# A change to a kernel

A Trainium2 kernel in raw Bass. Each change is traced through the code before it is run; then its result is given, and at the end why.

## The inputs

From the reference program:

~~~python
D_MODEL = 1024
BATCH = 1
SEQ = 256
DEPTH = 1
CHUNK = 64
GLA_HEADS = 4
GLA_DK = 64
GLA_DV = 128
GLA_GATE_RANK = 16
GLA_TAU = 16.0
ATT_HEADS = 8
ATT_DH = 64
IDX_HEADS = 8
IDX_DH = 32
TOPK_MAX = 256
Q_BLOCK = CHUNK
REL_BUCKETS = 32
REL_MAX_DIST = 128
N_GROUPS = 4
EXPERTS_PER_GROUP = 8
N_EXPERTS = N_GROUPS * EXPERTS_PER_GROUP
EXPERT_TOPK = 2
D_EXPERT = 128
EPS = 1e-6
GLA_QK_W = GLA_HEADS * GLA_DK
GLA_V_W = GLA_HEADS * GLA_DV
ATT_W = ATT_HEADS * ATT_DH
IDX_Q_W = IDX_HEADS * IDX_DH
SPLITS = (GLA_QK_W, GLA_QK_W, GLA_V_W, GLA_V_W, GLA_GATE_RANK, ATT_W, ATT_W, ATT_W, IDX_Q_W, IDX_DH, IDX_HEADS, D_MODEL, D_MODEL)
D_IN = 2 * GLA_QK_W + 2 * GLA_V_W + GLA_GATE_RANK + 3 * ATT_W + IDX_Q_W + IDX_DH + IDX_HEADS + 2 * D_MODEL
DEPTH_2 = 2
N_A_LAYERS = DEPTH_2 // 2
N_B_LAYERS = DEPTH_2 - N_A_LAYERS
D_FF = 2816
D_RNN = 1344
N_LRU_BLOCKS = 16
LRU_BLOCK = D_RNN // N_LRU_BLOCKS
CONV_WIDTH = 4
LRU_C = 8.0
N_HEADS = 16
HEAD_DIM = 64
Q_BLOCK_2 = 128
def setup_inputs(seed=0):
    out = dict(first_inputs(seed))
    for name, value in second_inputs(seed + 1).items():
        if name != "x":
            out[name + "_2"] = value
    return out
def setup_inputs(seed=0):
    import zlib
    import numpy as np
    out = dict(_drawn_inputs(seed))
    spreads = {}
    factors = {'g_gla': 4.161,
     'g_q': 8.0,
     'g_k': 8.0,
     'b_re': 8.0,
     'rg_b_a_2': 21.656,
     'rg_b_x_2': 8.0,
     'rel_bias': 3.267,
     'b_rg': 6.391,
     'ffn1_post_g_2': 2.727,
     'ffn2_post_g_2': 3.395,
     'kv_norm_g_2': 2.914}
    for name, (base, spread) in spreads.items():
        noise = np.random.default_rng([zlib.crc32(name.encode()), seed]).standard_normal(out[name].shape)
        drawn = base * np.exp(spread * noise) if base else spread * noise
        out[name] = jnp.asarray(drawn.astype(out[name].dtype))
    for name, factor in factors.items():
        out[name] = (out[name] * factor).astype(out[name].dtype)
    return out
~~~

## The kernel

This version passes the check below. Parts that the changes do not touch are left out, as marked.

~~~python
from contextlib import ExitStack
import numpy as np
import concourse.bass as bass
from concourse import mybir
F32 = mybir.dt.float32
F32R = mybir.dt.float32r
I32 = mybir.dt.int32
ALU = mybir.AluOpType
ACT = mybir.ActivationFunctionType
AX_X = mybir.AxisListType.X
P = 128
D = 1024
T = 256
NT = T // P
KT = D // P
CH = 64
EPS = 1e-6
RING = 6
PIECE = 1024
WID = 512
C_QA, C_KA, C_VA, C_RA, C_AL = 0, 256, 512, 1024, 1536
C_QB, C_KB, C_VB, C_QI, C_KI, C_WI, C_GA = 1552, 2064, 2576, 3088, 3344, 3376, 3384
MIXW = C_GA
D_IN = C_GA + 2 * D
E_N = 32
FF = 2816
FT = FF // P
RNN = 1344
NB, BW = 16, 84
RB, RN, RG = 112, 3, 4
BAND = ((0, 168), (0, 336), (112, 336))
BAND_AT = (0, 168, 448)
# ... lines 33 to 47 left out
        lo, hi = CONST[name]
# ... lines 49 to 61 left out
    for at in (0, 32, 64, 96):
# ... lines 63 to 84 left out
class Plan:
# ... lines 86 to 94 left out
    def step(self, i):
        return 2 if i + 1 < len(self.real) and not self.real[i + 1] else 1
def ffn_flags(n):
    return [True, True, False] + [True] * (3 * n - 2)
PLAN = Plan()
# ... lines 100 to 116 left out
RG_CHUNKS = [(RNN * z + c * WID, min(WID, RNN - c * WID)) for z in (1, 0) for c in range(3)]
HID0 = {"moe": 0, "ffn0": E_N, "ffn1": E_N + FT, "ffn2": E_N + 2 * FT, "ffn3": E_N + 3 * FT}
# ... lines 119 to 121 left out
def two_blocks(nc, A, consts, out):
    with ExitStack() as ctx:
# ... lines 124 to 127 left out
        def over(name, cols, dt, home, at, parts=P):
# ... lines 129 to 131 left out
        ps = ctx.enter_context(nc.psum_tensor("ps", [P, 8, 512], F32))
        raw = sb("raw", [RING, PIECE])
        w_hi = sb("w_hi", [RING, PIECE], F32R)
        w_lo = sb("w_lo", [RING, PIECE], F32R)
        x_res = sb("x_res", [NT, D])
        diag = sb("diag", [NT, P])
        rb = sb("rb", [T])
        xT_both = sb("xT_both", [2, KT, T], F32R)
        xT_hi, xT_lo = xT_both[:, 0], xT_both[:, 1]
        hid_hi = sb("hid_hi", [2, T], F32R)
        hid_lo = sb("hid_lo", [2, T], F32R)
        hid_sil = sb("hid_sil", [4, T])
        hid, sil = hid_sil[:, 0:2, :], hid_sil[:, 2:4, :]
# ... lines 145 to 156 left out
        lo_done = sem("lo_done")
        used = sem("used")
# ... lines 159 to 166 left out
        norm_rb = sem("norm_rb")
        norm_tr = sem("norm_tr")
        gate_scaled = sem("gate_scaled")
# ... lines 170 to 172 left out
        norm_hi = sem("norm_hi")
        xT_ready = sem("xT_ready")
        silu_done = sem("silu_done")
        hid_mul = sem("hid_mul")
        hid_scl = sem("hid_scl")
        hid_cmb = sem("hid_cmb")
        hid_hi_ok = sem("hid_hi_ok")
        hid_ready = sem("hid_ready")
# ... lines 181 to 189 left out
        def sig(name):
            if name not in names:
                names[name] = sem(name)
            return names[name]
        def C(name, rows=P):
            lo, hi = CONST[name]
            return con[0:rows, lo:hi]
        ident = C("ident")
        def ar(at, n, parts=P):
            return arena[0:parts, at:at + n]
        small_at = [0]
        def sm(n):
            at = small_at[0]
# ... lines 203 to 209 left out
        S_BR = sm(36)
        S_SSQ = sm(2)
        S_RSTD = sm(2)
        S_SQRT = sm(2)
        S_YSQRT = sm(2)
        S_WARM = sm(1)
# ... lines 216 to 229 left out
        def s_(at, n=1, parts=P):
            return small[0:parts, at:at + n]
# ... lines 232 to 260 left out
        wr_hi = sb("wr_hi", [KT, 36], F32R)
        wr_lo = sb("wr_lo", [KT, 36], F32R)
        strip_dram = nc.dram_tensor("strip_dram", (8, 384), F32, kind="Internal")
        comb_dram = nc.dram_tensor("comb_dram", (E_N, T), F32, kind="Internal")
        comb_b = ar(0, E_N * T).rearrange("p (e t) -> p e t", e=E_N)
        R_ = E_N * T
        lg = ar(R_, 72).rearrange("p (t c) -> p t c", t=NT)
        combT = ar(R_ + 96, 256)
        lgT = ar(R_ + 1700, 256, 36)
# ... lines 270 to 317 left out
        RB_AT = {1: 1, 2: 2, 4: 3, 5: 4, 7: 5, 8: 6}
# ... lines 319 to 325 left out
        def slot_view(buf, s, kn, cw, parts=P):
            return buf[0:parts, s, 0:kn * cw].rearrange("p (k c) -> p k c", k=kn)
# ... lines 328 to 336 left out
        def col_piece(ph, w, f):
            if ph == "moe":
                return w.rearrange("e (p k) c -> e p k c", p=P)[bass.ds(f, 1)].rearrange("e p k c -> (e p) k c")
            return w.rearrange("(p k) (f c) -> p k f c", p=P, c=P)[:, :, bass.ds(f, 1), :].rearrange("p k f c -> p k (f c)")
        def row_piece(ph, w, f):
            if ph == "moe":
                return w[bass.ds(f, 1)].rearrange("e p c -> (e p) c")
            return w.rearrange("(f p) c -> f p c", p=P)[bass.ds(f, 1)].rearrange("f p c -> (f p) c")
        @block.sync
        def _(sp):
            def piece(i, dst, src, w=None, slot_i=None):
                if w is not None:
                    sp.wait_ge(lo_done, w)
                elif i >= RING:
                    sp.wait_ge(lo_done, i - RING + 1)
                s = (i if slot_i is None else slot_i) % RING
                sp.dma_start(dst(s), src).then_inc(raw_in[s], 16)
            sp.dma_start(con[:, 0:P + 1], consts[:, 0:P + 1]).then_inc(sig("ident_in"), 16)
            for t in range(NT):
                sp.dma_start(x_res[:, t, :], x2[:, t, :]).then_inc((x_in, sig("x1_in"))[t], 16)
# ... lines 357 to 365 left out
            def feed_forward(ph, n):
                wg, wu, wd = moe_w if ph == "moe" else ffn_w[ph]
                b = PLAN.start[ph]
                def square(s):
                    return slot_view(raw, s, KT, P)
                def flat(s):
                    return raw[:, s, :]
                def step(f, last=False):
                    piece(b + 3 * f, square, col_piece(ph, wg, f))
# ... lines 375 to 383 stand in the diff
                    for j in range(2):
                        srcs += [col_piece(ph, wg, fs[j + 1]), col_piece(ph, wu, fs[j + 1]), row_piece(ph, wd, fs[j])]
                    for j in range(6):
                        piece(None, flat if j % 3 == 2 else square, srcs[j], w=w[j], slot_i=b + 6 + j)
                piece(b + 3 * n, flat, row_piece(ph, wd, n - 1))
            w_in = A["w_in"][0]
            for i, (k0, kn) in enumerate(A_KS):
# ... lines 391 to 393 left out
            for c0 in IN_COLS:
                for k0 in range(0, KT, 2):
                    piece(i, lambda s: slot_view(raw, s, 2, WID), chunk_src(w_in, c0, WID, k0, 2))
                    i += 1
                    if i == 6:
                        sp.dma_start(con[:, P + 1:CN], consts[:, P + 1:CN]).then_inc(const_in, 16)
# ... lines 400 to 425 left out
            for t in range(NT):
                for h in range(2):
                    r = slice(h * WID, (h + 1) * WID)
                    sp.wait_ge(x_ready, X_FINAL + 2 * t + h + 1)
                    sp.dma_start(out2[:, t, r], x_res[:, t, r]).then_inc(sig("out_done"), 16)
            sp.wait_ge(sig("out_done"), 64)
        @block.gpsimd
        def _(pool):
# ... lines 434 to 441 left out
            pool.wait_ge(used, 3)
# ... lines 443 to 461 left out
            pool.wait_ge(sig("strip_out"), 16)
            for h in range(8):
                pool.dma_start(bias_rev[:, h, :], bass.AP(strip_dram, 384 * h, [[1, P], [1, T]]))\
                    .then_inc(sig("bias_in"), 16)
# ... lines 466 to 474 stand in the diff
                    pool.wait_ge(post_used, j)
                pool.dma_start(g_post[:], posts[j % 3][j // 3:j // 3 + 1, :].broadcast_to([P, D])).then_inc(post_in, 16)
                if j == 3:
                    pool.wait_ge(sig("fc_ok"), 1)
                    pool.dma_start(fk[64:65, :, :], fn).then_inc(sig("fk_rows"), 16)
                    pool.dma_start(fk[65:66, :, :], C("rows", 16)).then_inc(sig("fk_rows"), 16)
                if j == 4:
                    pool.wait_ge(used, PLAN.start["q"])
                    pool.dma_start(fq[64:65, :, :], C("rows", 16)).then_inc(sig("fq_rows"), 16)
                    pool.dma_start(fq[65:66, :, :], fc).then_inc(sig("fq_rows"), 16)
                if j == 0:
# ... lines 486 to 488 left out
                    for name, w in (("rg_w_a_2", rg_wa), ("rg_w_x_2", rg_wx)):
                        v = A[name][0].rearrange("(g b) i o -> b i g o", b=4)
                        for blk in range(4):
                            for i in range(RN):
                                lo_, hi_ = max(blk * BW, i * RB), min((blk + 1) * BW, (i + 1) * RB)
                                if lo_ < hi_:
                                    at = BAND_AT[i] + blk * BW - BAND[i][0]
# ... lines 496 to 501 left out
        def _(pe):
            def mm3(o, a_hi, a_lo, b_hi, b_lo, start, stop):
                pe.matmul(o, a_hi, b_hi, start=start, stop=False)
                pe.matmul(o, a_hi, b_lo, start=False, stop=False)
                return pe.matmul(o, a_lo, b_hi, start=False, stop=stop)
            zeros = con[:, CONST["adm"][0] + P:CONST["adm"][0] + 2 * P]
            def keep_warm(n, bank, add_zeros=False, cols=T):
                for _ in range(n):
                    pe.matmul(ps[:, bank, 0:cols], zeros if add_zeros else ident, con[:, 0:cols], start=not add_zeros,
                              stop=not add_zeros)
            WARM = {1: (2, 2, 8), 2: (0, 0, 0), 3: (2, 2, 0), 4: (2, 3, 2), 5: (2, 3, 2), 7: (2, 3, 2), 8: (2, 3, 2)}
            def norm_group(n, t, g):
                if n == 0:
                    pe.wait_ge((x_in, sig("x1_in"))[t], 16)
                elif g == 0 and (n < 3 or t and n != 6):
                    pe.wait_ge(x_part, X_PART[n] + t * (n < 3))
                else:
                    pe.wait_ge(x_ready, X_AT[n] - 1 + t)
                v = x_res[:, t, :].rearrange("p (c k) -> p k c", k=KT)
                for k in range(4):
                    m = pe.transpose(ps[:, 4 + 2 * t + g, k * P:(k + 1) * P], v[:, 4 * g + k, :], ident)
                m.then_inc(norm_tr, 1)
# ... lines 524 to 528 left out
            def norm(n):
                for t in range(NT):
                    norm_tile(n, t)
                if n in WARM:
                    keep_warm(WARM[n][2], 3)
            def spread(n, bank):
                pe.wait_ge(norm_diag, 2 * RB_AT[n])
                for t in range(NT):
                    m = pe.matmul(ps[:, bank, t * P:(t + 1) * P], C("ones"), diag[:, t, :], start=True, stop=True)
                m.then_inc(sig("rb_ps"), 1)
            def token_major(i, bank, k0, kn, cw, first, last, kslot=None, xT=(xT_hi, xT_lo)):
                s = i % RING
                pe.wait_ge(lo_done, i + 1)
# ... lines 542 to 548 left out
                m.then_inc(used, PLAN.step(i))
# ... lines 550 to 554 left out
            def channel_major(s, o, step, xT=(xT_hi, xT_lo)):
                hi, lo = slot_view(w_hi, s, KT, P), slot_view(w_lo, s, KT, P)
                for k in range(KT):
                    m = mm3(o, hi[:, k, :], lo[:, k, :], xT[0][:, k, :], xT[1][:, k, :], k == 0, k == KT - 1)
                m.then_inc(used, step)
            def channel_major_wide(s, bank, step, both):
# ... lines 561 to 568 left out
                m.then_inc(used, step)
            def first_pair(n, i, outs, steps):
                views = [(slot_view(w_hi, (i + z) % RING, KT, P), slot_view(w_lo, (i + z) % RING, KT, P)) for z in range(2)]
                norm_tile(n, 0)
                keep_warm(WARM[n][1], 7)
                for z in range(2):
                    pe.wait_ge(lo_done, i + z + 1)
                for g in range(2):
                    norm_group(n, 1, g)
                keep_warm(WARM[n][2], 3)
                for g in range(2):
                    pe.wait_ge(norm_hi, 4 * n + 3 + g)
                    for z, (hi, lo) in enumerate(views):
                        for k in range(4 * g, 4 * g + 4):
                            pe.matmul(outs[z], hi[:, k, :], xT_hi[:, k, :], start=k == 0, stop=False)
                            pe.matmul(outs[z], lo[:, k, :], xT_hi[:, k, :], start=False, stop=False)
                pe.wait_ge(xT_ready, 4 * (n + 1))
                for z, (hi, lo) in enumerate(views):
# ... lines 587 to 593 stand in the diff
                    s = (b + 3 * par) % RING
                    pe.wait_ge(lo_done, i + 1)
                    channel_major_wide(s, 4 + par, 1, both)
                    if between:
                        between()
                    pe.wait_ge(lo_done, i + 2)
                    channel_major_wide((s + 1) % RING, 6 + par, 1, both)
                def up_narrow(i, par, step):
                    s = (b + 3 * par) % RING
                    xT = (both[:, 0], both[:, 1])
                    pe.wait_ge(lo_done, i + 1)
                    channel_major(s, ps[:, 4 + par, 0:T], 1, xT)
                    pe.wait_ge(lo_done, i + 2)
                    channel_major((s + 1) % RING, ps[:, 6 + par, 0:T], step, xT)
                def down(hc, i, par, first, last, s=None, tiles=range(NT)):
                    if s is None:
                        s = (b + 3 * (1 - par) + 2) % RING
                    pe.wait_ge(hid_ready, hc)
                    pe.wait_ge(lo_done, i + 1)
                    for t in tiles:
                        c = slice(t * P, (t + 1) * P)
                        for h in range(2):
                            r = slice(h * WID, (h + 1) * WID)
# ... lines 617 to 633 stand in the diff
                f = n - 2
                up(None, f * 3 + b, 0)
                down(f + c0, f * 3 + b + 2, 1, False, False)
                up_narrow(f * 3 + b + 3, 1, 1)
                s = (b + 3 * n) % RING
                down(c0 + n - 1, b + 3 * n - 1, 0, False, False, tiles=(0,))
# ... lines 640 to 657 left out
            def qk_transposes(z, bank):
                for a4 in range(4):
                    for t in range(NT):
                        c0 = (C_QB, C_KB)[z] + a4 * P
# ... lines 662 to 667 left out
            for t in range(NT):
                pe.wait_ge(xT_ready, 2 * t + 2)
                for i, (k0, kn) in enumerate(A_KS):
                    pe.wait_ge(lo_done, i + 1)
# ... lines 672 to 675 left out
                    if t:
                        m.then_inc(used, 1)
# ... lines 678 to 717 left out
            for a2 in range(2):
                for t in range(NT):
                    at = 4 * a2 + 2 * t
# ... lines 721 to 798 left out
            def branch(j):
# ... lines 800 to 802 left out
                bank = ((2, 0), (6, 4))[z][h]
# ... lines 804 to 836 left out
            def out_half(k, t):
                i = PLAN.start["out"] + k
                s = i % RING
                c = slice(t * P, (t + 1) * P)
                pe.wait_ge(lo_done, i + 1)
                for h in range(2):
                    r = slice(h * WID, (h + 1) * WID)
                    m = mm3(ps[:, 2 * t + h, :], xT_hi[:, k, c], xT_lo[:, k, c], w_hi[:, s, r], w_lo[:, s, r],
                            k == 0, k == KT - 1)
                if t:
                    m.then_inc(used, 1)
                elif k == KT - 1:
                    m.then_inc(sig("out0_done"), 1)
# ... lines 850 to 852 left out
            for t in range(NT):
                out_half(0, t)
            mix_transposes(1)
            for k in (1, 2, 3):
                for t in range(NT):
                    out_half(k, t)
# ... lines 859 to 894 stand in the diff
                if g:
                    pe.wait_ge(sig("r_done"), RN * g)
                for j in range(RN):
                    at = RNN + (RN * g + j) * RB
                    for t in range(NT):
# ... lines 900 to 902 left out
            def gate_transposes(g):
# ... lines 904 to 908 left out
                for j in range(RN):
                    at = (RN * g + j) * RB
# ... lines 911 to 914 left out
            def rg_gates(g):
# ... lines 916 to 918 left out
                for z, w, ready in ((0, rg_wa, "r_ps"), (1, rg_wx, "i_ps")):
# ... lines 920 to 923 left out
                    for j in range(RN):
                        terms = ((0, 1), (1, 0, 2), (2, 1))[j]
                        for i in terms:
                            c1 = min(BAND[i][1], (j + 1) * RB)
                            at = BAND_AT[i] + j * RB - BAND[i][0]
# ... lines 929 to 931 left out
            def rg_out(g, tiles=range(RN), tokens=range(NT)):
                pe.wait_ge(sig("rgm_ok"), g + 1)
                for j in tiles:
# ... lines 935 to 937 left out
                    pe.wait_ge(lo_done, i + 1)
# ... lines 939 to 944 left out
                    if 1 in tokens:
                        m.then_inc(used, 1)
# ... lines 947 to 956 left out
            views = [(slot_view(w_hi, (PLAN.start["rgin"] + q) % RING, 2, WID),
                      slot_view(w_lo, (PLAN.start["rgin"] + q) % RING, 2, WID)) for q in range(4)]
            def rounded(t, g):
                pe.wait_ge(norm_hi, 4 * 3 + 2 * t + g + 1)
                for q in (2 * g, 2 * g + 1):
                    pe.wait_ge(lo_done, PLAN.start["rgin"] + q + 1)
                    for k in range(2):
                        for w in views[q]:
                            pe.matmul(ps[:, t, :], xT_hi[:, 2 * q + k, t * P:(t + 1) * P], w[:, k, :],
                                      start=q == 0 and k == 0 and w is views[q][0], stop=False)
# ... lines 967 to 1133 left out
        def _(act):
# ... lines 1135 to 1139 left out
            def hi(i, cols=PIECE, parts=P):
                if i >= len(PLAN.real) or not PLAN.real[i]:
                    return
                act.wait_ge(raw_in[i % RING], 16 * PLAN.real[i])
                if i >= RING:
                    act.wait_ge(used, i - RING + 1)
                act.activation(w_hi[0:parts, i % RING, 0:cols], raw[0:parts, i % RING, 0:cols], ACT.Copy)\
                    .then_inc(hi_done, PLAN.step(i))
            def gained(n, groups=range(4)):
                for j in groups:
# ... lines 1150 to 1154 left out
                    m.then_inc(norm_hi, 1)
# ... lines 1156 to 1161 left out
            def norm(n, ahead=None):
# ... lines 1163 to 1186 left out
            def spread(n, bank):
                act.wait_ge(sig("rb_ps"), RB_AT[n])
                act.activation(rb[:], ps[:, bank, 0:T], ACT.Copy).then_inc(norm_rb, 1)
            def sqrt_table():
                act.activation(s_(S_WARM), C("eps"), ACT.Sqrt)
            def silu(count, par):
                act.wait_ge(gate_scaled, count)
                act.activation(sil[:, par, :], sil[:, par, :], ACT.Silu).then_inc(silu_done, 1)
            def hi_at(s, w_raw, w_used):
                act.wait_ge(raw_in[s], w_raw)
                act.wait_ge(used, w_used)
# ... lines 1198 to 1210 stand in the diff
                        for j in range(3):
                            off = 3 * par + 3 + j
                            s = (b + off) % RING
                            fill = 16 * PLAN.real[b + 6 + off]
                            hi_at(s, h8 + (fill - 16), i0 + (off - RING + 1))
                        silu(act.snap(f + (c0 + par + 1)), par)
                f = n - 2
                for i in (b + 3 * f + 3, b + 3 * f + 4, b + 3 * f + 5):
                    hi(i)
                silu(c0 + f + 1, f % 2)
                f = n - 1
                hi(b + 3 * n)
                silu(c0 + f + 1, f % 2)
                for i in range(b + 3 * n + 1, b + 3 * n + 1 + 3):
                    hi(i)
            def y_squares(j, w, half):
                sqrt_table()
                for t in range(NT):
                    if t == 0:
                        act.wait_ge(y0_done, half)
                    else:
                        act.wait_ge(used, w)
# ... lines 1233 to 1250 left out
            def evict(c, dst, f=ACT.Copy):
                act.wait_ge(used, 3 + 4 * c)
# ... lines 1253 to 1258 left out
            act.wait_ge(used, 3)
# ... lines 1260 to 1332 left out
            act.activation(s_(S_SP, RT, RB), s_(S_SP, RT, RB), ACT.Exp).then_inc(sig("lam_exp"), 1)
# ... lines 1334 to 1342 left out
            def softmax(h, logit, mins, sums, pbuf, sg, at=0):
                for t in range(NT):
                    c = slice(0, P) if t == 0 else slice(P, 3 * P)
                    act.wait_ge(sig(sg), 2 * (at + h) + t + 1)
# ... lines 1347 to 1349 left out
            def pt_copy(h, src_sg, dst, nbuf, sg, pv_sg, bank, at=0):
                act.wait_ge(sig(src_sg), at + h + 1)
                if h >= nbuf:
                    act.wait_ge(sig(pv_sg), at + h - nbuf + 1)
                act.activation(dst[:, h % nbuf, :], ps[:, bank, 0:384], ACT.Copy).then_inc(sig(sg), 1)
# ... lines 1355 to 1376 left out
            mix_split(0)
            his(53, 54)
            mix_split(1)
            his(55, 56, 57, 58)
            hi(PLAN.start["moe"])
# ... lines 1382 to 1403 stand in the diff
            feed_forward("ffn0", FT)
            y_squares(0, PLAN.start["rgin"], 2)
            norm(3, PLAN.start["rgin"] + 3)
            def rg_his(first, last):
                for q in range(first, last + 1):
# ... lines 1409 to 1413 left out
            def rg_evict(c):
                act.wait_ge(used, PLAN.start["rgin"] + sum(len(k_groups(RG_CHUNKS[q][1])) for q in range(c + 1)))
                if c == 0:
                    act.wait_ge(norm_rstd, R_AT[3])
                c0, cw = RG_CHUNKS[c]
# ... lines 1419 to 1430 left out
            def rg_decays(g):
# ... lines 1432 to 1436 left out
                for j in range(RN):
                    sp_ = s_(S_SP + RN * g + j, 1, RB)
                    act.activation(av[:, j, :], gr[:, j, :], ACT.Exp, scale=sp_).then_inc(act_chain, 1)
# ... lines 1440 to 1446 left out
            def rg_hidden(g):
                act.wait_ge(sig("mul_ok"), g + 1)
                if g == 2:
                    act.wait_ge(used, PLAN.start["rgout"])
                act.activation(m_hi[g], hv[g % 2], ACT.Copy).then_inc(sig("rgm_hi"), 1)
# ... lines 1452 to 1557 left out
        def _(dve):
# ... lines 1559 to 1563 left out
            def lo(i, cols=PIECE, parts=P):
                if i >= len(PLAN.real) or not PLAN.real[i]:
                    return
                dve.wait_ge(hi_done, i + 1)
                s = i % RING
                dve.tensor_tensor(w_lo[0:parts, s, 0:cols], raw[0:parts, s, 0:cols], w_hi[0:parts, s, 0:cols].bitcast(F32),
                                  ALU.subtract).then_inc(lo_done, PLAN.step(i))
# ... lines 1571 to 1595 left out
            def norm(n, ahead=(), first=()):
# ... lines 1597 to 1600 left out
                for j in range(4):
                    t, g = j // 2, j % 2
                    dve.wait_ge(norm_hi, 4 * n + j + 1)
# ... lines 1604 to 1608 left out
                    m.then_inc(xT_ready, 1)
# ... lines 1610 to 1614 left out
                if n != 6:
                    for t in range(NT):
                        row_rsqrt(s_(S_RSTD + t), s_(S_SSQ + t), s_(S_SQRT + t), norm_ssq, norm_sqrt, norm_rstd,
                                  R_AT[n] - 1 + t)
                        if n in RB_AT:
                            dve.tensor_scalar(diag[:, t, :], ident, s_(S_RSTD + t), None, ALU.mult).then_inc(norm_diag, 1)
            def scale_gate(w_used, par, bank, both=None):
                if both is None:
                    dve.wait_ge(used, w_used)
                    dve.tensor_tensor(sil[:, par, :], ps[:, bank, 0:T], rb[:], ALU.mult).then_inc(gate_scaled, 1)
                    return
                dve.wait_ge(used, w_used)
                dve.tensor_reduce(sil[:, par, :], ps[:, bank, :].rearrange("p (a t) -> p t a", a=2), AX_X, ALU.add)\
# ... lines 1628 to 1634 stand in the diff
                    beside()
                dve.wait_ge(hid_scl, cnt)
                if e is not None:
                    dve.tensor_tensor(sil[:, par, :], sil[:, par, :], comb_b[:, bass.ds(e, 1), :].rearrange("p e t -> p (e t)"),
                                      ALU.mult).then_inc(hid_cmb, 1)
                    dve.wait_ge(hid_cmb, cmb)
                if both is None:
                    dve.wait_ge(used, w_used)
                    dve.tensor_tensor(hid[:, par, :], sil[:, par, :], ps[:, bank, 0:T], ALU.mult).then_inc(hid_mul, 1)
                else:
                    dve.wait_ge(used, w_used)
                    dve.tensor_reduce(hid[:, par, :], ps[:, bank, :].rearrange("p (a t) -> p t a", a=2), AX_X, ALU.add)\
                        .then_inc(up_sum, 1)
# ... lines 1648 to 1683 stand in the diff
                            off = 3 * par + 3 + j
                            lo_at((b + off) % RING, i0 + (off + 1))
                            if j == 1:
                                scale_gate(i0 + (3 * par + 1), par, 4 + par, dve.snap(f + (w0 + par)))
                        c = dve.snap(f + (c0 + par + 1))
                        e = dve.snap(f + par) if moe else None
# ... lines 1690 to 1693 left out
            def residual(w, first):
                for t in range(NT):
                    if t == 0:
                        dve.wait_ge(first, 1)
                    else:
                        dve.wait_ge(used, w)
# ... lines 1700 to 1705 left out
            def post_norm(j, w, y0, half):
# ... lines 1707 to 1709 left out
                for t in range(NT):
                    if t == 0:
                        dve.wait_ge(y0_done, y0)
                    else:
                        dve.wait_ge(used, w)
# ... lines 1715 to 1840 left out
            dve.tensor_tensor(wr_lo[:], w_r, wr_hi[:].bitcast(F32), ALU.subtract).then_inc(sig("wr_ok"), 1)
# ... lines 1842 to 1904 left out
            def oa_remainder(z):
                dve.wait_ge(sig("oaT_hi"), z + 1)
                r = slice(4 + 2 * z, 6 + 2 * z)
                dve.tensor_tensor(xT_lo[:, r, :].rearrange("p k t -> p (k t)"), ps[:, 5, :],
                                  xT_hi[:, r, :].rearrange("p k t -> p (k t)").bitcast(F32), ALU.subtract).then_inc(sig("oaT_ok"), 1)
# ... lines 1910 to 1923 left out
            for h in range(2):
                r = slice(h * WID, (h + 1) * WID)
                dve.wait_ge(evicted, 8 + h)
                dve.wait_ge(used, B + 2 * (h + 1))
# ... lines 1928 to 1931 left out
            def mix(h):
                r = slice(h * WID, (h + 1) * WID)
                dve.wait_ge(evicted, 10 + h)
                dve.wait_ge(used, B + 4 + 2 * (h + 1))
# ... lines 1936 to 1952 left out
            lo(PLAN.start["moe"])
            lo(PLAN.start["moe"] + 1)
            residual(PLAN.start["moe"], sig("out0_done"))
            norm(1)
            for q in (3, 4):
# ... lines 1958 to 1964 stand in the diff
            el = lg[:, :, 4:36].rearrange("p t (g e) -> p t g e", g=4)
            def v2(i, n, at=0):
                return rt[i][:, 0:16].rearrange("p (t c) -> p t c", t=NT)[:, :, at:at + n]
            def bc(ap, n):
                return ap.unsqueeze(2).broadcast_to([P, NT, n])
            prio4 = C("prio")[:, 0:4].unsqueeze(1).broadcast_to([P, NT, 4])
# ... lines 1971 to 1978 left out
            dve.tensor_tensor(v2(0, 4), gl, bc(gmax, 4), ALU.subtract).then_inc(sig("rt_g"), 1)
# ... lines 1980 to 1989 left out
            link(dve.tensor_reduce(v1, eg, AX_X, ALU.max))
            o1, o2 = v2(9, 8), v2(12, 8)
            first_of(o1, eg, v1, prio8, 8, v2(13, 8), tb)
            link(dve.scalar_tensor_tensor(v2(14, 8), o1, NEG, eg, ALU.mult, ALU.add))
# ... lines 1994 to 1999 stand in the diff
            link(dve.tensor_scalar(w1, d, 1.0, None, ALU.add))
            link(dve.tensor_tensor(w1, w1, rt[2][:, 0:2], ALU.mult))
            link(dve.reciprocal(w1, w1))
            link(dve.tensor_tensor(w2_, w1, d, ALU.mult))
            link(dve.tensor_tensor(o1, o1, bc(w1, 8), ALU.mult))
            link(dve.tensor_tensor(o2, o2, bc(w2_, 8), ALU.mult))
            link(dve.tensor_tensor(o1, o1, o2, ALU.add))
            for t in range(NT):
                m = dve.tensor_tensor(rt[18 + t][:, 0:32].rearrange("p (g e) -> p g e", g=4),
# ... lines 2009 to 2015 stand in the diff
            def softplus():
                y, s1, s2, acc = (s_(S_SP, RT, RB), s_(S_TMP, RT, RB), s_(S_TMP + 32, RT, RB), s_(S_TMP + 64, RT, RB))
                dve.wait_ge(sig("lam_exp"), 1)
                link(dve.tensor_scalar(s2, y, 2.0, None, ALU.add))
# ... lines 2020 to 2238 left out
~~~

## The check

Each version is built for the chip and then run in the instruction-level simulator with its race detector on. The run must end, and the outputs must be finite and agree with the reference within bounds. A version can fail by a data race, a semaphore race, a deadlock, NaN or inf, wrong values, a read of memory that it has not written, or a refusal by the build. The simulator fills memory that was never written with NaN and refuses most reads of bytes that still belong to an earlier tile.

## Change 1, to the kernel above

~~~diff
--- before.py
+++ after.py
@@ -375,9 +375,17 @@
                     piece(b + 3 * f + 1, square, col_piece(ph, wu, f))
                     if f:
                         piece(b + 3 * f + 2, flat, row_piece(ph, wd, f - 1))
-                step(0)
-                step(1)
-                with sp.Fori(1, n // 2) as g:
+                if ph == "moe":
+                    for f in range(4):
+                        at = b + (0, 3, 5, 7)[f]
+                        piece(at, square, col_piece(ph, wg, f))
+                        piece(at + 1, square, col_piece(ph, wu, f))
+                    for f in range(3):
+                        piece(b + 9 + f, flat, row_piece(ph, wd, f))
+                else:
+                    step(0)
+                    step(1)
+                with sp.Fori(2 if ph == "moe" else 1, n // 2) as g:
                     w = [sp.snap(g * 6 + (b + j - RING + 1)) for j in range(6)]
                     fs = [sp.snap(g * 2 - 1), sp.snap(g * 2), sp.snap(g * 2 + 1)]
                     srcs = []
@@ -466,9 +474,9 @@
             pool.wait_ge(sig("combT_ok"), 1)
             pool.dma_start(comb_dram.ap(), combT[0:E_N, :]).then_inc(sig("comb_out"), 16)
             pool.wait_ge(sig("comb_out"), 16)
-            for e0 in range(2, E_N, 10):
-                pool.dma_start(comb_b[:, e0:e0 + 10, :],
-                               bass.AP(comb_dram, e0 * T, [[0, P], [T, 10], [1, T]])).then_inc(sig("comb_in"), 16)
+            for e0, en in ((2, 4), (6, 12), (18, 14)):
+                pool.dma_start(comb_b[:, e0:e0 + en, :],
+                               bass.AP(comb_dram, e0 * T, [[0, P], [T, en], [1, T]])).then_inc(sig("comb_in"), 16)
             posts = [A["ffn1_post_g_2"], A["mix_post_g_2"], A["ffn2_post_g_2"]]
             for j in range(6):
                 if j:
@@ -587,7 +595,7 @@
                     for k in range(KT):
                         m = pe.matmul(outs[z], hi[:, k, :], xT_lo[:, k, :], start=False, stop=k == KT - 1)
                     m.then_inc(used, steps[z])
-            def feed_forward(ph, n, after_first, between, after_second=None, both=xT_both, norm_n=None):
+            def feed_forward(ph, n, begin, between, after_second=None, both=xT_both, norm_n=None):
                 b = PLAN.start[ph]
                 c0 = HID0[ph]
                 def up(f, i, par, between=None):
@@ -617,17 +625,20 @@
                             m = mm3(ps[:, 2 * t + h, :], hid_hi[:, par, c], hid_lo[:, par, c],
                                     w_hi[:, s, r], w_lo[:, s, r], first, last)
                     m.then_inc(used if 1 in tiles else sig("half_down") if not last else y0_done, 1)
-                if norm_n is None:
-                    up_narrow(b, 0, PLAN.step(b + 1))
+                if ph == "moe":
+                    begin()
+                    for f in range(3):
+                        down(c0 + f + 1, b + 9 + f, f % 2, f == 0, False, s=(b + 9 + f) % RING)
                 else:
-                    first_pair(norm_n, b, (ps[:, 0, 0:T], ps[:, 1, 0:T]), (1, PLAN.step(b + 1)))
-                if after_first:
-                    after_first()
-                up(1, b + 3, 1, between)
-                if after_second:
-                    after_second()
-                down(c0 + 1, b + 5, 0, True, False)
-                with pe.Fori(2, n - 2, 2) as f:
+                    if norm_n is None:
+                        up_narrow(b, 0, PLAN.step(b + 1))
+                    else:
+                        first_pair(norm_n, b, (ps[:, 0, 0:T], ps[:, 1, 0:T]), (1, PLAN.step(b + 1)))
+                    up(1, b + 3, 1, between)
+                    if after_second:
+                        after_second()
+                    down(c0 + 1, b + 5, 0, True, False)
+                with pe.Fori(4 if ph == "moe" else 2, n - 2, 2) as f:
                     for par in range(2):
                         up(None, f * 3 + (b + 3 * par), par)
                         down(f + (c0 + par), f * 3 + (b + 3 * par + 2), 1 - par, False, False)
@@ -859,36 +870,80 @@
             pe.wait_ge(sig("mixT_ok"), 2)
             for t in range(NT):
                 out_half(4, t)
-            for t in range(NT):
-                for k in (5, 6, 7):
-                    out_half(k, t)
-            norm(1)
-            pe.wait_ge(xT_ready, 8)
-            pe.wait_ge(sig("wr_ok"), 1)
-            for k in range(KT):
-                m = mm3(ps[0:36, 1, 0:T], wr_hi[:, k, :], wr_lo[:, k, :], xT_hi[:, k, :], xT_lo[:, k, :],
-                        k == 0, k == KT - 1)
-            m.then_inc(sig("router_ps"), 1)
+            for k in (5, 6, 7):
+                out_half(k, 0)
+            out_half(5, 1)
+            out_half(6, 1)
+            for g in range(2):
+                norm_group(1, 0, g)
+            out_half(7, 1)
+            def routed(k, xT, w, start, stop):
+                return pe.matmul(ps[0:36, 2, 0:T], w[:, k, :], xT[:, k, :], start=start, stop=stop)
+            def moe_begin():
+                b = PLAN.start["moe"]
+                views = [(slot_view(w_hi, (b + z) % RING, KT, P), slot_view(w_lo, (b + z) % RING, KT, P)) for z in range(2)]
+                keep_warm(WARM[1][1], 7)
+                for g in range(2):
+                    norm_group(1, 1, g)
+                keep_warm(WARM[1][2], 3)
+                pe.wait_ge(sig("wr_ok"), 1)
+                for z in range(2):
+                    pe.wait_ge(lo_done, b + z + 1)
+                def rounded(g):
+                    for z, (hi, lo) in enumerate(views):
+                        for k in range(4 * g, 4 * g + 4):
+                            pe.matmul(ps[:, z, 0:T], hi[:, k, :], xT_hi[:, k, :], start=k == 0, stop=False)
+                            pe.matmul(ps[:, z, 0:T], lo[:, k, :], xT_hi[:, k, :], start=False, stop=False)
+                for g in range(2):
+                    pe.wait_ge(norm_hi, 4 + 3 + g)
+                    for k in range(4 * g, 4 * g + 4):
+                        routed(k, xT_hi, wr_hi, k == 0, False)
+                        routed(k, xT_hi, wr_lo, False, False)
+                    if g == 0:
+                        rounded(0)
+                pe.wait_ge(xT_ready, 8)
+                for k in range(KT):
+                    m = routed(k, xT_lo, wr_hi, False, k == KT - 1)
+                m.then_inc(sig("router_ps"), 1)
+                rounded(1)
+                logit_transposes()
+                for z, (hi, lo) in enumerate(views):
+                    for k in range(KT):
+                        m = pe.matmul(ps[:, z, 0:T], hi[:, k, :], xT_lo[:, k, :], start=False, stop=k == KT - 1)
+                    m.then_inc(used, (1, PLAN.step(b + 1))[z])
+                def one_up(i, bank):
+                    pe.wait_ge(lo_done, i + 1)
+                    channel_major(i % RING, ps[:, bank, 0:T], 1)
+                one_up(b + 3, 5)
+                spread(1, 2)
+                one_up(b + 4, 7)
+                one_up(b + 5, 4)
+                combine_transposes()
+                one_up(b + 6, 6)
+                combine_rows()
+                pe.wait_ge(gate_scaled, 2)
+                one_up(b + 7, 5)
+                pe.wait_ge(hid_mul, 2)
+                one_up(b + 8, 7)
+                pe.wait_ge(sig("comb01_ok"), 1)
             def logit_transposes():
                 pe.wait_ge(sig("lgT_ok"), 1)
                 for t in range(NT):
-                    m = pe.transpose(ps[:, 0, 64 * t:64 * t + 36], lgT[:, t * P:(t + 1) * P], ident[0:36, 0:36])
+                    m = pe.transpose(ps[:, 3, 64 * t:64 * t + 36], lgT[:, t * P:(t + 1) * P], ident[0:36, 0:36])
                 m.then_inc(sig("logits_ps"), 1)
             def combine_transposes():
-                keep_warm(5, 1)
                 pe.wait_ge(sig("comb_ok"), 1)
                 for t in range(NT):
                     m = pe.transpose(ps[0:E_N, 2, t * P:(t + 1) * P], rt[18 + t][:, 0:E_N], ident)
                 m.then_inc(sig("combT_ps"), 1)
+            def combine_rows():
                 pe.wait_ge(norm_rb, RB_AT[1])
                 pe.wait_ge(sig("combT_ok"), 1)
                 for e in range(2):
                     m = pe.matmul(ps[:, 3, e * T:(e + 1) * T], C("first", E_N)[:, e * P:(e + 1) * P], combT[0:E_N, :],
                                   start=True, stop=True)
                 m.then_inc(sig("comb01_ps"), 1)
-                keep_warm(8, 1)
-                pe.wait_ge(sig("comb01_ok"), 1)
-            feed_forward("moe", E_N, logit_transposes, lambda: spread(1, 3), combine_transposes)
+            feed_forward("moe", E_N, moe_begin, None)
             feed_forward("ffn0", FT, None, lambda: spread(2, 3), norm_n=2)
             def rec_transposes(g):
                 pe.wait_ge(evicted, EV_RG + (1, 2, 2, 3)[g])
@@ -1198,13 +1253,13 @@
                 act.activation(w_hi[:, s, :], raw[:, s, :], ACT.Copy).then_inc(hi_done, 1)
             def feed_forward(ph, n):
                 b, c0 = PLAN.start[ph], HID0[ph]
-                for f in (0, 1):
+                for f in (0, 1) if ph != "moe" else ():
                     for i in (b + 3 * f + 3, b + 3 * f + 4, b + 3 * f + 5)[0 if f else AHEAD[ph]:]:
                         hi(i)
                     if f == 0 and ph in SPREAD:
                         spread(SPREAD[ph], 3)
                     silu(c0 + f + 1, f)
-                with act.Fori(2, n - 2, 2) as f:
+                with act.Fori(4 if ph == "moe" else 2, n - 2, 2) as f:
                     i0 = act.snap(f * 3 + b)
                     h8 = act.snap(f * 8)
                     for par in range(2):
@@ -1382,22 +1437,38 @@
             hi(PLAN.start["moe"] + 1)
             sqrt_table()
             norm(1)
+            M = PLAN.start["moe"]
+            hi(M + 3)
+            hi(M + 4)
             act.wait_ge(sig("router_ps"), 1)
-            act.activation(lgT, ps[0:36, 1, 0:T], ACT.Copy).then_inc(sig("lgT_ok"), 1)
-            for q in (3, 4, 5):
-                hi(PLAN.start["moe"] + q)
+            act.activation(lgT, ps[0:36, 2, 0:T], ACT.Copy).then_inc(sig("lgT_ok"), 1)
+            hi(M + 5)
+            act.activation(s_(S_WARM), C("eps"), ACT.Exp)
             act.wait_ge(sig("rt_g"), 1)
             for t in range(NT):
                 act.activation(rt[1][:, 8 * t:8 * t + 4], rt[0][:, 8 * t:8 * t + 4], ACT.Exp,
                                accum_out=rt[2][:, t:t + 1]).then_inc(sig("rt_e"), 1)
+            hi(M + 6)
             act.wait_ge(sig("rt_d"), 1)
             act.activation(rt[11][:, 0:2], rt[10][:, 0:2], ACT.Exp).then_inc(sig("rt_e"), 1)
-            spread(1, 3)
+            spread(1, 2)
+            hi(M + 7)
             act.wait_ge(sig("combT_ps"), 1)
             act.activation(combT[0:E_N, :], ps[0:E_N, 2, 0:T], ACT.Copy).then_inc(sig("combT_ok"), 1)
+            hi(M + 8)
+            silu(1, 0)
+            silu(2, 1)
             act.wait_ge(sig("comb01_ps"), 1)
             act.activation(comb_b[:, 0:2, :].rearrange("p e t -> p (e t)"), ps[:, 3, :], ACT.Copy)\
                 .then_inc(sig("comb01_ok"), 1)
+            hi(M + 9)
+            hi(M + 10)
+            silu(3, 0)
+            hi(M + 11)
+            hi(M + 12)
+            silu(4, 1)
+            hi(M + 13)
+            hi(M + 14)
             feed_forward("moe", E_N)
             sqrt_table()
             norm(2, PLAN.start["ffn0"] + 3)
@@ -1628,7 +1699,21 @@
                     .then_inc(gate_sum, 1)
                 dve.wait_ge(gate_sum, both)
                 dve.tensor_tensor(sil[:, par, :], sil[:, par, :], rb[:], ALU.mult).then_inc(gate_scaled, 1)
-            def hidden(w_silu, w_used, par, e, cnt, cmb, bank, beside=None, both=None):
+            def unweighted(f, w_used, bank):
+                dve.wait_ge(silu_done, f + 1)
+                dve.tensor_tensor(sil[:, f, :], sil[:, f, :], rb[:], ALU.mult).then_inc(hid_scl, 1)
+                dve.wait_ge(hid_scl, f + 1)
+                dve.wait_ge(used, w_used)
+                dve.tensor_tensor(hid[:, f, :], sil[:, f, :], ps[:, bank, 0:T], ALU.mult).then_inc(hid_mul, 1)
+            def weighted(f):
+                dve.wait_ge(hid_mul, f + 1)
+                dve.tensor_tensor(hid[:, f, :], hid[:, f, :], comb_b[:, f, :], ALU.mult).then_inc(hid_cmb, 1)
+                dve.wait_ge(hid_cmb, f + 1)
+                dve.tensor_copy(hid_hi[:, f, :], hid[:, f, :]).then_inc(hid_hi_ok, 1)
+                dve.wait_ge(hid_hi_ok, f + 1)
+                dve.tensor_tensor(hid_lo[:, f, :], hid[:, f, :], hid_hi[:, f, :].bitcast(F32), ALU.subtract)\
+                    .then_inc(hid_ready, 1)
+            def hidden(w_silu, w_used, par, e, cnt, cmb, bank, beside=None, both=None, free=None):
                 dve.wait_ge(silu_done, w_silu)
                 dve.tensor_tensor(sil[:, par, :], sil[:, par, :], rb[:], ALU.mult).then_inc(hid_scl, 1)
                 if beside:
@@ -1648,36 +1733,56 @@
                     dve.wait_ge(up_sum, both)
                     dve.tensor_tensor(hid[:, par, :], sil[:, par, :], hid[:, par, :], ALU.mult).then_inc(hid_mul, 1)
                 dve.wait_ge(hid_mul, cnt)
+                if free is not None:
+                    dve.wait_ge(used, free)
                 dve.tensor_copy(hid_hi[:, par, :], hid[:, par, :]).then_inc(hid_hi_ok, 1)
                 dve.wait_ge(hid_hi_ok, cnt)
                 dve.tensor_tensor(hid_lo[:, par, :], hid[:, par, :], hid_hi[:, par, :].bitcast(F32), ALU.subtract)\
                     .then_inc(hid_ready, 1)
             def feed_forward(ph, n, norm_n, beside=None, low=False):
                 b, c0, moe = PLAN.start[ph], HID0[ph], ph == "moe"
-                w0 = c0 - 2 * list(HID0).index(ph)
-                pre = 2 if moe else 0
+                w0 = c0 - 2 * list(HID0).index(ph) - 3
                 def step(f, pieces, beside=None):
                     for i in pieces[:2]:
                         lo(i)
                     if f == 0:
                         dve.wait_ge(norm_rb, RB_AT[norm_n])
                     banks = (0, 1) if low and f == 0 else (4 + f % 2, 6 + f % 2)
-                    wide = w0 + f if 0 < f < n - 1 else None
+                    wide = w0 + f if (3 if moe else 0) < f < n - 1 else None
                     scale_gate(b + 3 * f + 1, f % 2, banks[0], wide)
                     for i in pieces[2:]:
                         lo(i)
                     c = c0 + f + 1
                     hidden(c, b + 3 * f + 2, f % 2, f if moe else None, c, f + 1, banks[1], beside, wide)
-                if pre:
-                    step(0, [b + 5])
+                if moe:
+                    dve.wait_ge(norm_rb, RB_AT[1])
+                    scale_gate(b + 1, 0, 0)
+                    scale_gate(b + 4, 1, 5)
+                    lo(b + 7)
+                    unweighted(0, b + 3, 1)
+                    unweighted(1, b + 5, 7)
+                    lo(b + 8)
+                    lo(b + 9)
+                    dve.wait_ge(sig("comb01_ok"), 1)
+                    weighted(0)
+                    weighted(1)
+                    lo(b + 10)
+                    scale_gate(b + 6, 0, 4)
+                    lo(b + 11)
+                    dve.wait_ge(sig("comb_in"), 16)
+                    hidden(3, b + 7, 0, 2, 3, 3, 6, free=b + 10)
+                    lo(b + 12)
+                    scale_gate(b + 8, 1, 5)
+                    lo(b + 13)
+                    hidden(4, b + 9, 1, 3, 4, 4, 7, free=b + 11)
+                    lo(b + 14)
+                    dve.wait_ge(sig("comb_in"), 48)
                 else:
                     step(0, [b + 3, b + 4, b + 5][AHEAD[ph]:])
-                step(1, [b + 6, b + 7, b + 8])
+                    step(1, [b + 6, b + 7, b + 8])
                 if beside:
                     beside()
-                if moe:
-                    dve.wait_ge(sig("comb_in"), 48)
-                with dve.Fori(2, n - 2, 2) as f:
+                with dve.Fori(4 if moe else 2, n - 2, 2) as f:
                     i0 = dve.snap(f * 3 + b)
                     for par in range(2):
                         for j in range(3):
@@ -1958,7 +2063,7 @@
                 lo(PLAN.start["moe"] + q)
             dve.wait_ge(sig("logits_ps"), 1)
             for t in range(NT):
-                m = dve.scalar_tensor_tensor(lg[:, t, :], ps[:, 0, 64 * t:64 * t + 36], s_(S_RSTD + t), s_(S_BR, 36),
+                m = dve.scalar_tensor_tensor(lg[:, t, :], ps[:, 3, 64 * t:64 * t + 36], s_(S_RSTD + t), s_(S_BR, 36),
                                              ALU.mult, ALU.add)
             link(m)
             gl = lg[:, :, 0:4]
@@ -1994,6 +2099,7 @@
             link(dve.tensor_reduce(vv2, v2(14, 8), AX_X, ALU.max))
             first_of(o2, v2(14, 8), vv2, prio8, 8, v2(13, 8), tb)
             dve.tensor_tensor(rt[10][:, 0:2], vv2, v1, ALU.subtract).then_inc(sig("rt_d"), 1)
+            lo(PLAN.start["moe"] + 5)
             dve.wait_ge(sig("rt_e"), 3)
             d = rt[11][:, 0:2]
             w1, w2_ = rt[15][:, 0:2], rt[15][:, 8:10]
@@ -2009,7 +2115,7 @@
                                       o1[:, t].unsqueeze(1).broadcast_to([P, 4, 8]),
                                       v2(4, 4)[:, t].unsqueeze(2).broadcast_to([P, 4, 8]), ALU.mult)
             m.then_inc(sig("comb_ok"), 1)
-            dve.wait_ge(sig("comb01_ok"), 1)
+            lo(PLAN.start["moe"] + 6)
             feed_forward("moe", E_N, 1)
             residual(PLAN.start["ffn0"], y0_done)
             norm(2, ahead=(PLAN.start["ffn0"] + 3,))
~~~

### Trace

1. The hunks, in order.
- SP: the moe prologue loads gate/up for f=0..3 at b, b+3, b+5, b+7 and down rows at b+9..b+11. Its loop starts at g=2.
- Pool: the `comb_b` fill becomes 4, 12 and 14 experts, 16 each on `comb_in`.
- PE feed_forward: moe uses `begin()`, then three `down` calls. The loop starts at 4.
- PE routing: the `out_half` order changes, the router goes to bank 2, logits to bank 3, f0 to banks 0/1, spread to bank 2, and combine rows stay in bank 3. The `norm_rb` wait moves into `combine_rows`.
- ACT: the loop starts at 4, with explicit `hi` and `silu` calls up to M+14 and silu 4. `spread(1, 2)` replaces `spread(1, 3)`.
- DVE: `unweighted`, `weighted` and `free` are new. `w0` shifts by 3, the moe prologue is hand-ordered, logits are read from bank 3, and `lo(M+5)` and `lo(M+6)` are placed inside the routing.

2. Piece numbering. At g=2, j=0..5 covers pieces b+12..b+17 with fs=[3,4,5]. The sources are wg4, wu4, wd3, wg5, wu5, wd4. The prologue supplied everything below b+12, with wd0..wd2 at b+9..b+11. Slots use b+6+j, equal modulo 6 to b+12+j. PE at f=4 reads gate b+12, up b+13 and down b+14 (slot b+2, and 14 mod 6 = 2), which holds wd3. At f=30 the same arithmetic leads to b+3n for the last row piece. Consistent.

3. Counts of `used`. f0 ends at b+1, then b+3 (step 2 over the absent b+2). Pieces b+3..b+8 bring b+4..b+9, and the three downs bring b+10, b+11, b+12. DVE waits b+1 (bank 0), b+3 (bank 1), b+4 (bank 5), b+5 (bank 7), b+6 (bank 4), b+7 (bank 6), b+8 (bank 5) and b+9 (bank 7). Each matches its producer. `gate_sum` in moe runs over f=4..30, 27 values, from 4-3=1. ffn0 has w0=32-2-3=27, so f=1 expects 28. ffn1 has w0=54-4-3=47, which is 27+20. Consistent.

4. Does reuse of `hid_hi` overtake a down? f=2 waits `free=b+10` (down 0) and f=3 waits b+11 (down 1). At f=4 the wait for b+14 is behind down 2 in PE order. `one_up(b + 7, 5)` overwrites the gate bank only after `gate_scaled` 2, and `one_up(b + 8, 7)` only after `hid_mul` 2. These close.

5. Can the queues deadlock? ACT `hi(M+6)` needs used M+1, which PE gives after logits, needing only `lgT_ok` from earlier ACT work. DVE `lo(b+9)` needs ACT past `comb01_ps`. PE reaches that after `one_up(b + 6, 6)`, whose `lo` precedes feed_forward on DVE. ACT `silu(3,0)` needs DVE past `lo(b+10)`, and `hi(M+10)` stands before it. `silu(4,1)` needs `hidden(3)` with used b+10, hence down 0, hence `hid_ready` 1 and `lo_done` b+10, both earlier. The ACT loop at f=4 begins at b+15 with h8=32, two turns of 16 above 0. No cycle is found.

6. Early `norm_group(1, 0, g)`: it needs the t=0 residual, which needs `out0_done`, now given by `out_half(7, 0)` before it. `lo(moe+1)` needs used moe-4, reached by then. The body of `residual` is partly left out. The router's bank 2 was read by the t=1 residual; `norm_group(1, 1, 1)` waits `x_ready` first. Closed.

7. Bank 3. Keep-warm, then logits, follow in PE order. DVE reads after `logits_ps`. `combine_rows` writes it after `combT_ok`, which follows `comb_ok`, which follows that DVE read. Closed.

8. Bank 2, access by access.
- Router: PE writes `ps[0:36, 2]` and ACT copies to `lgT` with `lgT_ok`. PE waits that in `logit_transposes`, so the spread matmul may follow.
- Spread: PE writes `ps[:, 2, 0:256]` and increments `rb_ps`. ACT reads `ps[:, bank, 0:T]` into `rb` and increments `norm_rb`.
- Combine: PE writes `ps[0:E_N, 2, ...]` in `combine_transposes`.

Does anything order ACT's `rb` copy before this last write? PE waits in between are `lo_done` b+5 and b+6, then `comb_ok`. `lo(M+5)` stands on DVE before the wait for `rt_e` 3, and it rests on `hi(M+5)`, well before the spread on ACT.

9. Ancestry of `comb_ok`. ACT's order is `hi(M + 6)`, wait `rt_d`, Exp with `rt_e` reaching 3, then `spread(1, 2)`. DVE waits `rt_e` 3 and runs w1, w2_, o1, o2 and the products to `comb_ok`, all printed, with no wait on `norm_rb` or a later ACT increment. The Exp precedes the `rb` copy, so its increment says nothing about the copy. DVE's `norm_rb` wait comes inside feed_forward, after `comb_ok`. PE's stands in `combine_rows`, after the transposes and one more projection. The `combT_ps` wait on ACT follows the write, so it cannot order it either. Before the change, the spread used bank 3 and the combine transposes bank 2, so that wait position was enough. Now the read of partitions 0..31 of bank 2 and the PE write of the same bytes are unordered. The Trainium skill's page on PSUM says a TensorE write against a ScalarE read of one bank and quadrant must be guarded by a semaphore. If the write came first, `rb` would take transpose data.

10. `comb_in`. Pool issues three DMAs back to back on one semaphore, and DVE now waits 16 while up to 48 are in flight. The Trainium skill's page on DMA warns that, with shared semaphores, a later DMA's engine increments can fill an earlier count. The 16 therefore does not prove that experts 2..5 landed. This is a second fault, of the semaphore kind, met only after `comb01_ok`.

11. Ranking. The piece, `used` and `gate_sum` numbering holds and no deadlock appears. Bank 2 is unordered by program structure whatever the timing, and its PE write precedes the combine DMAs and the partial `comb_in` wait. The forecast is a data race between ACT's spread copy and PE's combine transposes in bank 2, with the `comb_in` wait as the runner-up.

Verdict before the run: it fails with a data race (chance of passing: 4 in 100).

### Result

The version failed with a data race.

~~~text
PsumBankConflict: PSUM bank conflict (core 0): PE WRITE(ps) and the earlier Activation READ(ps) both use PSUM bank 2, partitions 0-31, and nothing orders them: the earlier instruction is Activation instruction #188 and engine PE is only synchronized with Activation instructions through #187.
Prior Instruction I-5908 : ACT Activation wait:S[rb_ps]>=1 out=[dt.float32@rb_set:[[256, 128], [1, 256]]] in=[dt.float32@ps_set+1024:[[4096, 128], [1, 256]], 0, 1, 0] func=ActivationFunctionType.Copy  update:S[norm_rb]++1
Current Instruction I-2022 :  PE Matmult wait:S[comb_ok]>=1 out=[dt.float32@ps_set+1024:[[4096, 32], [1, 128]]] in=[dt.float32@con_set:[[2079, 128], [1, 128]], dt.float32@arena_set+9744:[[17040, 128], [1, 32]]] start_tensor_calc=True stop_tensor_calc=True is_transpose=True tile_size=(128, 32) tile_position=(0, 0) 
~~~

## Trying a fix

Step 9 found it: `I-5908` (Activation #188, raising `norm_rb`) reads bank 2; `I-2022` follows only `comb_ok`, covering #187. PE needs `norm_rb` before `combine_transposes` writes. Step 10's unordered `comb_in` increments need a Pool wait after the first DMA.

~~~diff
--- before.py
+++ after.py
@@ -476,4 +476,6 @@
             pool.wait_ge(sig("comb_out"), 16)
             for e0, en in ((2, 4), (6, 12), (18, 14)):
+                if e0 == 6:
+                    pool.wait_ge(sig("comb_in"), 16)
                 pool.dma_start(comb_b[:, e0:e0 + en, :],
                                bass.AP(comb_dram, e0 * T, [[0, P], [T, en], [1, T]])).then_inc(sig("comb_in"), 16)
@@ -933,4 +935,5 @@
                 m.then_inc(sig("logits_ps"), 1)
             def combine_transposes():
+                pe.wait_ge(norm_rb, RB_AT[1])
                 pe.wait_ge(sig("comb_ok"), 1)
                 for t in range(NT):
@@ -938,5 +941,4 @@
                 m.then_inc(sig("combT_ps"), 1)
             def combine_rows():
-                pe.wait_ge(norm_rb, RB_AT[1])
                 pe.wait_ge(sig("combT_ok"), 1)
                 for e in range(2):
~~~

PE now passes `norm_rb` 1 only after the `rb` copy, and that copy needs nothing from the combine transposes, so no cycle arises. Pool issues experts 6..31 only after the first 16 increments, so a count of 16 proves experts 2..5 landed and 48 stays reachable. No semaphore or memory is added. The remaining risk is another fault hidden behind the bank conflict, likely in lines left out around the early `norm_group` or the reordered pieces. Chance of passing: 80 in 100.

The patched version passed the check.

The pass confirms that the `norm_rb` wait orders bank 2 without a deadlock and that no further fault shows; the patched version was not run on a chip. The patch cures the fault. The Pool wait was not tested alone. It orders more than the partial count needs: the DMAs of 12 and 14 experts no longer overlap the first. A separate semaphore for the first DMA would keep that overlap, with DVE's counts split accordingly.

## Why change 1 failed

The deciding rule is in the Trainium skill's PSUM page: accesses by two engines to one bank and quadrant need a semaphore between them. Before the change, spread used bank 3 and the combine transposes bank 2, so a `norm_rb` wait after the transposes sufficed.

For `comb_in`, an increment that a wait did not count is safe only if it is ordered after that wait or after the increments that the wait counted. The three DMAs issued back to back gave neither for DVE's wait for 16.

A chip is exposed too. An overlap raises `PSUM_COLLISION` and mostly gives the reader wrong data, and an early write would feed transpose data to `rb`. The DVE chain probably gives ACT time, but guarantees nothing (not run).

The trace in hindsight. Steps 8 and 9 decided it: the access list for bank 2, then the ancestry of `comb_ok`, which does not include ACT's copy to `rb`.

The recounts hold: `used` b+10 after down 0, 27 `gate_sum` values for f=4..30, then 28 as ffn0's first and 47 as ffn1's `w0`. Step 6 leaned on the partly left-out `residual`.

Step 10's second fault is real by the rule for counted increments and by the skill's DMA page, but the failing run did not report it. The patched version does not have it: Pool waits for 16 on `comb_in` before it issues the DMA with e0 == 6, so DVE's 16 stands for the first DMA alone and its later 48 for all three. The pass of the patched version supports the slot and deadlock counts of steps 2 to 5 in the simulator.

To carry over. When a change moves a PSUM result to another bank, list every access to the new bank and check that the next writer is ordered after the last reader has finished, by that reader's own increment or by one on a later compute instruction or drain of its engine; an increment made by an earlier instruction on that reader's engine does not do it. When a wait is lowered to part of a DMA semaphore's total, check that every increment of that semaphore which the wait does not count is ordered after the wait or after the increments that the wait counts.
